# A change to a kernel

A Trainium2 kernel in Tile. Each change is traced through the code before it is run; then its result is given, and at the end why.

## The inputs

From the reference program:

~~~python
D_MODEL = 1024
BATCH = 1
SEQ = 1024
DEPTH = 1
HEAD_DIM = 64
W_FOX = (D_MODEL * 3 // 8) // HEAD_DIM * HEAD_DIM
N_HEADS_FOX = W_FOX // HEAD_DIM
CONV_CH = D_MODEL // 4
W_DIL = D_MODEL - W_FOX - CONV_CH
N_HEADS_DIL = W_DIL // HEAD_DIM
DILATION_PAIRS = ((128, 1), (512, 4), (2048, 16))
CONV_K = 31
FFN_CONV_K = 3
D_FF = ((8 * D_MODEL // 3 + 127) // 128) * 128
Q_BLOCK = 128
EPS = 1e-6
OFF_QA = 0
OFF_KA = OFF_QA + W_FOX
OFF_VA = OFF_KA + W_FOX
OFF_FA = OFF_VA + W_FOX
OFF_QB = OFF_FA + N_HEADS_FOX
OFF_KB = OFF_QB + W_DIL
OFF_VB = OFF_KB + W_DIL
OFF_GV = OFF_VB + W_DIL
OFF_GG = OFF_GV + CONV_CH
N_IN = OFF_GG + CONV_CH
kernel_name = 'hybrid_fox_dilated_conformer_convffn'
_first_inputs = setup_inputs
_narrow_inputs = setup_inputs
~~~

The reference program's inputs, by name, type and shape:

~~~text
x: float32 [1, 1024, 1024]
ln1_g: float32 [1, 1024]
w_in: float32 [1, 1024, 2822]
b_forget: float32 [1, 6]
g_out_fox: float32 [1, 384]
g_out_dil: float32 [1, 384]
conv_w: float32 [1, 31, 256]
conv_b: float32 [1, 256]
cnorm_g: float32 [1, 256]
cnorm_b: float32 [1, 256]
w_o: float32 [1, 1024, 1024]
ln2_g: float32 [1, 1024]
w_up: float32 [1, 1024, 5632]
ffn_conv_w: float32 [1, 3, 5632]
ffn_conv_b: float32 [1, 5632]
w_down: float32 [1, 2816, 1024]
g_final: float32 [1024]
~~~

## The kernel

This version passes the check below. Parts that the changes do not touch are left out, as marked.

~~~python
from itertools import chain
from contextlib import ExitStack, nullcontext
import concourse.bass as bass
import concourse.tile as tile
from concourse import mybir
from concourse._compat import with_exitstack
F32 = mybir.dt.float32
F32R = mybir.dt.float32r
BF16 = mybir.dt.bfloat16
AF = mybir.ActivationFunctionType
ALU = mybir.AluOpType
PSUM = bass.MemoryType.PSUM
P = 128
S = 1024
D = 1024
DT = D // P
NT = S // P
HALF = 512
NFOX = 6
NPAIR = 3
DFF = 2816
NFF = DFF // P
EPS = 1e-6
BIG = 1e30
WS = (2, 2, 0.6, 2, 0.6, 2, 0.6, 2)
WT = (1.4, 1.0, 1.8, 1.4, 1.4, 1.4, 2.2, 0.2)
TOTAL = sum(WS) + sum((n // 2 + 1) * w for n, w in enumerate(WT))
# ... lines 28 to 38 stand in the diff
NL = NFF - LAST
C_LN1, C_LN2, C_GF, C_GFOX, C_GDIL = 0, 8, 16, 24, 27
C_CB, C_CNG, C_CNB, C_CW = 30, 32, 34, 36
C_FW = C_CW + 62
# ... lines 43 to 46 left out
def hybrid_trunk(ctx: ExitStack, tc: tile.TileContext, xT, par, win, wvf, wo, wup, wdn,
                 tri, ident, dtab, outT):
    nc = tc.nc
    V, A, G, T = nc.vector, nc.scalar, nc.gpsimd, nc.tensor
    cp = ctx.enter_context(tc.tile_pool(name="cp", bufs=1))
    wp = ctx.enter_context(tc.tile_pool(name="wp", bufs=4))
    ap_ = ctx.enter_context(tc.tile_pool(name="ap", bufs=16))
# ... lines 54 to 62 left out
    def col(c):
        return prm[:, c:c + 1]
    def act_tile(name, dt=F32R):
        return ap_.tile([P, S], dt, tag="act", name=name, bufs=16)
    def pair_tile(name, shape=None, dt=F32R):
        return ap_.tile(shape or [P, S], dt, tag="pair", name=name, bufs=8)
    def load_w(src, kt, name, hi_eng=None):
        with tc.high_priority():
            raw = wp.tile([P, 4, P], F32, tag="raw", name=f"raw_{name}", bufs=2)
            nc.sync.dma_start(raw[:, 0:kt, :], src)
            hi = wp.tile([P, 4, P], F32R, tag="wh", name=f"wh_{name}", bufs=3)
            lo = wp.tile([P, 4, P], F32R, tag="wl", name=f"wl_{name}", bufs=3)
            if hi_eng is G:
                G.tensor_scalar(hi[:, 0:kt], raw[:, 0:kt], 1.0, 0.0, op0=ALU.mult, op1=ALU.add)
            elif hi_eng is V:
                V.tensor_copy(hi[:, 0:kt], raw[:, 0:kt])
            else:
                A.copy(hi[:, 0:kt], raw[:, 0:kt])
            G.tensor_sub(lo[:, 0:kt], raw[:, 0:kt], hi[:, 0:kt].bitcast(F32))
        return [(hi[:, j, :], lo[:, j, :]) for j in range(kt)]
    def load_chunk(src, kt, name, **kw):
        w = []
        for k0 in range(0, kt, 4):
            n = min(4, kt - k0)
            w += load_w(src[:, k0:k0 + n, :], n, f"{name}_{k0}", **kw)
        return w
# ... lines 89 to 91 left out
        T.matmul(ps, lhsT=wh, rhs=xh[:, sl], start=first, stop=False, **kw)
        T.matmul(ps, lhsT=wh, rhs=xl[:, sl], start=False, stop=False, **kw)
        T.matmul(ps, lhsT=wl, rhs=xh[:, sl], start=False, stop=last, **kw)
    def mm_gen(ps, ws, xs, sl):
        n = len(ws)
        for i in range(n):
            mm3(ps, ws[i], xs[i], sl, i == 0, i == n - 1)
            yield
    def drain(gen):
        for _ in gen:
            pass
    def mm_all(ps, ws, xs, sl):
        drain(mm_gen(ps, ws, xs, sl))
    def colsum(ps, *srcs):
        for n, o in enumerate(srcs):
            T.matmul(ps, lhsT=onf, rhs=o, start=n == 0, stop=n == len(srcs) - 1)
    def rsqrt(out, ps, n_mean, v, t):
        A.activation(t, ps, AF.Ln, scale=1.0 / n_mean, bias=epst)
        V.tensor_scalar(v, ps, -0.5 / n_mean, -0.5 * EPS, op0=ALU.mult, op1=ALU.add)
        A.activation(out, t, AF.Exp, scale=-0.5)
        V.tensor_mul(t, out, out)
# ... lines 113 to 118 stand in the diff
        A.dma_start(g1c, par[:, C_LN1:C_LN1 + DT])
        A.dma_start(prm, par)
        idf = bp.tile([P, P], F32, name="idf")
        A.dma_start(idf, ident)
        trf = bp.tile([P, P], F32, tag="tr", name="trf", bufs=1)
        A.dma_start(trf, tri)
        idb = [bp.tile([P, P], BF16, name=f"idb{r}") for r in range(2)]
        mkb = [bp.tile([P, P], BF16, name=f"mkb{r}") for r in range(2)]
        ps1 = cb_.enter_context(tc.tile_pool(name="ps1", bufs=2, space=PSUM))
        def sp_tile(name, shape=None, dt=F32):
            return bp.tile(shape or [P, S], dt, tag="sp", name=name, bufs=6)
        def y_tile(name):
            return bp.tile([P, S], F32, tag="y", name=name, bufs=4)
        def mm_ps(name):
            return ps1.tile([P, HALF], F32, tag="mm", name=name, bufs=2)
        def s_ps(name):
            return ps1.tile([P, HALF], F32, tag="sc", name=name, bufs=5)
        def pt_ps(name):
            return ps1.tile([P, HALF], F32, tag="sc", name=name, bufs=5)
        def half_rsqrt(out, ps, n_mean, name):
            v = bp.tile([P, HALF], F32, tag="ph", name=f"{name}v", bufs=2)
            t = bp.tile([P, HALF], F32, tag="pl", name=f"{name}t", bufs=2)
            rsqrt(out, ps, n_mean, v, t)
        order = (12, 14, 13, 15)
        xs = []
        acc = bp.tile([P, S], F32, tag="cbA", name="xacc", bufs=1)
# ... lines 145 to 172 left out
        r1b = cp.tile([P, S], F32, tag="rb", name="r1b", bufs=1)
# ... lines 174 to 195 left out
        def gates1():
            for dst, wi in ((us[1], 13), (gsg[1], 15)):
                w = load_chunk(win[wi], 8, f"w{wi}")
                for i in range(2):
                    ps = mm_ps(f"g{wi}_{i}")
                    drain(between(mm_gen(ps, w, xs, HS[i]), taps, 2))
# ... lines 202 to 214 left out
        def between(gen, taps, every):
            for n, x in enumerate(gen):
                if n % every == every - 1:
                    next(taps, None)
                yield x
# ... lines 220 to 231 left out
        taps = conv_taps(0)
# ... lines 233 to 240 left out
            vf = bp.tile([P, 390], F32, tag="ev", name=f"vf{t}", bufs=2)
# ... lines 242 to 256 left out
                qs = bp.tile([P, HALF], F32, tag="ev", name=f"qs{pr}_{i}", bufs=2)
# ... lines 258 to 271 left out
                ks = bp.tile([P, HALF], F32, tag="ev", name=f"ks{pr}_{i}", bufs=2)
# ... lines 273 to 292 left out
                vs = bp.tile([P, HALF], F32, tag="ev", name=f"vs{pr}_{i}", bufs=2)
# ... lines 294 to 305 left out
        def attention(pr, a, bias, fox, y, ahead):
# ... lines 307 to 374 left out
            def values(i, h, m, av, phl):
                for kk in range(2):
                    kt = 2 * m + kk
                    vt = VSp[:, kt, 2 * h:2 * h + 2, :].rearrange("p f d -> p (f d)")
                    full = m < i or kk == 0
                    o = av[:, 0:256] if full else av[:, P:256]
                    r = slice(256 * kk, 256 * kk + 256 if full else 384)
                    T.matmul(o, lhsT=vt, rhs=phl[0][:, r], start=kt == 0, stop=False)
                    T.matmul(o, lhsT=vt, rhs=phl[1][:, r], start=False, stop=kt == 2 * i + 1)
            yield from scores(0)
            yield from scores(1)
            for i, h in steps:
# ... lines 387 to 404 left out
                if i < NT // 2 - 1 and pr < 2:
                    yield from scores(2 * i + 2 + h)
                values(i, h, i, av, prev)
                tmp = bp.tile([P, 256], F32, tag="yt", name=f"yt{pr}_{i}_{h}", bufs=1)
                with tc.high_priority():
                    A.copy(tmp[ro], av[rx])
                    V.tensor_add(y[ro, 256 * i:256 * i + 256], av[ro], tmp[ro])
# ... lines 412 to 417 stand in the diff
                due += weight * units / TOTAL
                while due >= 1:
# ... lines 420 to 425 stand in the diff
        ab, z, t2, pl_ = small("lf_a"), small("lf_z"), small("lf_t"), small("lf_p")
        V.tensor_scalar(ab, fgv, -1.0, None, op0=ALU.mult)
        V.tensor_tensor(ab, ab, fgv, op=ALU.min)
        A.activation(z, ab, AF.Exp)
        V.tensor_scalar(t2, z, 2.0, None, op0=ALU.add)
        V.reciprocal(t2, t2)
        V.tensor_mul(z, z, t2)
# ... lines 433 to 436 left out
        V.scalar_tensor_tensor(pl_, pl_, 1.0, z, op0=ALU.add, op1=ALU.mult)
        V.tensor_scalar(ab, fgv, 0.0, None, op0=ALU.min)
# ... lines 439 to 458 left out
            t = cp.tile([P, S], F32, tag="rb2", name=f"cb{h}", bufs=1) if h % 2 else \
# ... lines 460 to 463 left out
        def conv_norm(i):
            q, both = [], []
            def add():
                both.append(bp.tile([P, HALF], F32, tag="ev", name=f"cs{i}", bufs=2))
                G.tensor_add(both[0], yc[0][:, HS[i]], yc[1][:, HS[i]])
# ... lines 469 to 474 left out
            def squares():
                for c in range(2):
                    q.append(bp.tile([P, HALF], F32, tag="ph" if c else "pl", name=f"cq{i}{c}", bufs=2))
                    A.activation(q[c], yc[c][:, HS[i]], AF.Square)
                G.tensor_add(q[0], q[0], q[1])
            def scale():
                ps = pt_ps(f"cvar{i}")
                colsum(ps, q[0])
                rb = bp.tile([P, HALF], F32, tag="ev", name=f"crb{i}", bufs=2)
# ... lines 484 to 491 left out
        def group_norm(ys, i, name):
            q = [bp.tile([P, HALF], F32, tag=("pl", "ph")[c % 2], name=f"{name}q{i}{c}", bufs=2)
                 for c in range(3)]
            for c in range(3):
                A.activation(q[c], ys[c][:, HS[i]], AF.Square)
            for c in range(1, 3):
                V.tensor_add(q[0], q[0], q[c])
            ps = pt_ps(f"{name}ps{i}")
            colsum(ps, q[0])
            rb = bp.tile([P, HALF], F32, tag="ev", name=f"{name}r{i}", bufs=2)
            half_rsqrt(rb, ps, 384, f"{name}{i}")
# ... lines 503 to 532 stand in the diff
        drain(taps)
        gate_mul(1)
        taps = conv_taps(1)
        st = {}
        def after(gen, acts):
            for n, _ in enumerate(gen):
                yield
                if n in acts:
                    acts[n]()
# ... lines 542 to 545 left out
        def fill3():
            acc = cp.tile([P, S], F32, tag="rb2", name="rfacc", bufs=1)
            def squares(c, *hs):
                for h in hs:
                    q = acc[:, h] if c == 0 else bp.tile([P, HALF], F32, tag="ev", name=f"rfq{h.start}{c}", bufs=2)
# ... lines 551 to 553 left out
            def norm(i):
                ps = pt_ps(f"rfps{i}")
                colsum(ps, acc[:, HS[i]])
                rb = bp.tile([P, HALF], F32, tag="ev", name=f"rf{i}", bufs=2)
                half_rsqrt(rb, ps, 384, f"rfr{i}")
                for c in range(3):
                    G.tensor_mul(yf[c][:, HS[i]], yf[c][:, HS[i]], rb)
            a, b = HS
            yield from after(proj_q(4, at[4]), {F3[0]: lambda: squares(0, a, b), F3[1]: lambda: squares(1, a),
                                                F3[2]: lambda: squares(2, a), F3[3]: lambda: norm(0)})
            yield from after(proj_v(4, at[4]), {F3[4]: lambda: squares(1, b), F3[5]: lambda: squares(2, b),
# ... lines 565 to 572 stand in the diff
        drain(between(proj_k(0, at[0]), taps, 2))
        def start(pr):
            fox = pr < 3
            y = cp.tile([P, S], F32, tag="rb2", name="y4", bufs=1) if pr == 4 else y_tile(f"y{pr}")
            (yf if fox else yd).append(y)
# ... lines 578 to 584 left out
            def ahead():
                if pr < 5:
                    drain(fills[pr])
                    mains[pr + 1] = start(pr + 1)
                    for _ in range(AHEAD[1] if pr else 1):
                        yield next(mains[pr + 1])
# ... lines 591 to 598 stand in the diff
            if pr == 1:
                for c in range(2):
                    nc.sync.dma_start(ycd[c], yc[c])
            if pr == 4:
                for c in range(2):
                    t = sp_tile(f"ycr{c}")
                    nc.sync.dma_start(t, ycd[c])
# ... lines 606 to 617 stand in the diff
        return ps2.tile([P, HALF], F32, tag="up", name=name, bufs=8)
    def cb_tile(name, shape=None, dt=F32):
        return fp.tile(shape or [P, 2, HALF], dt, tag="cb", name=name, bufs=12)
    def x_tile(name):
        return fp.tile([P, 2, HALF], F32, tag="x", name=name, bufs=4)
    def ur_tile(name, shape=None):
        return fp.tile(shape or [P, S], F32, tag="ur", name=name, bufs=2)
    ring = []
    START = "RwwwwRw"
    def raw_tile(name, shape=None):
        ring.append(START[len(ring)] if len(ring) < len(START) else ring[-7])
# ... lines 629 to 659 stand in the diff
                   21: wup[NFF + j][:, 0:4], 22: wup[NFF + j][:, 4:8]}
        def tile_(name):
            return raw_tile(f"{name}_{j}")[:, 0:n]
        def block(b):
# ... lines 664 to 670 stand in the diff
            s2 = tile_("s2")
            V.tensor_sub(s2, s1, a11)
            V.tensor_sub(a21, a11, a21)
            a12 = block(12)
# ... lines 675 to 722 stand in the diff
    def wsplit(j, n, t, nk=4, eng=G):
        with tc.high_priority():
            wcount[0] += 1
            pool, tag, b = (fp, "x", 1) if wcount[0] % 4 == 0 else (wp, "", 3)
            hi = pool.tile([P, 4, P], F32R, tag=f"{tag}wh", name=f"wh{j}_{n}", bufs=b)[:, 0:nk]
            lo = pool.tile([P, 4, P], F32R, tag=f"{tag}wl", name=f"wl{j}_{n}", bufs=b)[:, 0:nk]
            A.copy(hi, t)
            eng.tensor_sub(lo, t, hi.bitcast(F32))
        return [(hi[:, k, :], lo[:, k, :]) for k in range(nk)]
    def prod(ps, n, w, x=None, first=True, **kw):
        x = x or [comb[PROD[n], k] for k in range(4)]
# ... lines 734 to 778 stand in the diff
        free[pool] -= 1
        if pool == "a":
            return ap_.tile(shape, dt, tag="act", name=name, bufs=16), pool
# ... lines 782 to 794 stand in the diff
            (6, (0,), lambda: V.tensor_add(u2, M[6], u1)),
            (5, (2,), lambda: V.tensor_add(h1, M[5], u2)),
            (3, (3,), lambda: V.tensor_add(g1, M[3], h1)),
            (7, (2,), lambda: V.tensor_add(h0, M[7], u2)),
            (5, (4, 5), lambda: V.tensor_add(h1, M[5], h0)),
            (4, (6,), lambda: V.tensor_sub(h0, h0, M[4])),
        ]
        done = set()
        def evict():
            for n, (m, need, f) in enumerate(rules):
# ... lines 805 to 819 stand in the diff
        wc = C_FW + 3 * (NFF * v + j)
        A.activation(cc, ur, AF.Identity, scale=col(wc + 2), bias=col(C_FB + NFF * v + j))
    def conv_tap(j, ur, cc, v, d):
        wc = C_FW + 3 * (NFF * v + j)
        V.scalar_tensor_tensor(cc[:, d:], ur[:, 0:S - d], col(wc + 2 - d), cc[:, d:],
                               op0=ALU.mult, op1=ALU.add)
    def cg_tile(j):
        return cp.tile([P, S], F32, tag="rb", name=f"cg{j}", bufs=1)
    def cv_tile(j):
        cvs[j] = x_tile(f"cv{j}")
        return cvs[j].rearrange("p i s -> p (i s)")
    def store(j):
# ... lines 832 to 836 left out
        b11, b12, b21, b22 = b1[:, 0], b1[:, 1], b2[:, 0], b2[:, 1]
        tiles = []
        def diffs():
# ... lines 840 to 842 left out
            ta, tb = tiles
            V.tensor_sub(ta[:, 1], b22, b12)
            V.tensor_sub(tb[:, 0], b12, b11)
        def sums():
            ta, tb = tiles
            V.tensor_add(ta[:, 0], ta[:, 1], b11)
            nc.sync.dma_start(td[p][:, 1:3, :], ta)
        def rest():
            ta, tb = tiles
# ... lines 852 to 854 left out
    def gate(j, urg, urv):
        cg, cv = cg_tile(j), cv_tile(j)
        for ur, cc, v in ((urg, cg, 0), (urv, cv, 1)):
            conv_first(j, ur, cc, v)
            for d in (1, 2):
                conv_tap(j, ur, cc, v, d)
        A.activation(cg, cg, AF.Silu)
        V.tensor_mul(cv, cv, cg)
# ... lines 863 to 873 stand in the diff
            nc.sync.dma_start(raw[j, b], src)
        def wsums(j, n):
            a11, a12, a21, a22 = (raw.get((j, b)) for b in (11, 12, 21, 22))
            if n == 1:
                raw[j, "s1"] = raw_tile(f"s1_{j}")
                V.tensor_add(raw[j, "s1"], a21, a22)
# ... lines 880 to 884 left out
            else:
                raw[j, "s4"] = raw_tile(f"s4_{j}")
                V.tensor_sub(raw[j, "s4"], a12, raw[j, "s2"])
        SRC = {1: 11, 4: 22, 6: "s2", 7: 21, 5: "s1", 2: 12, 3: "s4"}
        def prep(g):
# ... lines 890 to 899 stand in the diff
                A.copy(M[j, "u1"], M[j, "A"])
            elif k == 2:
                ur[j] = [None, ur_tile(f"urv{j}")]
                A.copy(ur[j][1][:, HS[0]], M[j, "A"])
            elif k == 3:
                h0 = ur[j][1][:, HS[0]]
                V.tensor_add(h0, M[j, 7], h0)
                V.tensor_sub(h0, h0, M[j, 4])
            elif k == 4:
                h1 = ur[j][1][:, HS[1]]
                A.copy(h1, M[j, "A"])
                V.tensor_add(h1, M[j, 7], h1)
            elif k == 5:
                ur[j][0] = ur_tile(f"urg{j}")
# ... lines 914 to 947 stand in the diff
                g = (j - FIRST) * NP + k
                if k == 0:
                    M[j, "A"] = bank(f"mA_{j}")
                elif n in (4, 7, 2):
                    M[j, n] = bank(f"m{n}_{j}")
# ... lines 953 to 966 left out
                if nxt and k == 4:
                    wsums(j + 1, 2)
                if nxt and k == 5:
# ... lines 970 to 978 stand in the diff
                    if nxt:
                        wsums(j + 1, 4)
        evict(n_last - 1, 6)
        for n in range(1, 5):
            after(n_last - 1, n)
        for f in tail[n_last - 1]:
# ... lines 985 to 988 left out
    def feed():
        while jobs and sum(free.values()):
# ... lines 991 to 999 left out
            src = loaded[p, c][:, (i + 1) % 2 if c else 0]
            t, pool = slot_tile(f"hc{p}_{n}", [P, 2, HALF], F32R)
            hc[p, n] = t, pool
            A.copy(t[:, 0, :], src)
            (V if (i + p) % 3 else G).tensor_sub(t[:, 1, :], src, t[:, 0, :].bitcast(F32))
    def release(n):
# ... lines 1006 to 1018 stand in the diff
        k0 = 2 * prs[0]
        for m in range(4):
            ka, kb = slice(k0, k0 + nk), slice(k0 + nk, k0 + 2 * nk)
            ws = wsum(f"d{g}_{m}", {11: wdn[m][:, ka], 12: wdn[m][:, kb],
                                    21: wdn[m + 4][:, ka], 22: wdn[m + 4][:, kb]}, nk)
            if (g, m) == (0, 1):
                gate(NFF - 1, *ur_last)
# ... lines 1026 to 1032 stand in the diff
                prod(ps, n, w, x=[hc[p, n][0] for p in prs])
                with tc.high_priority():
                    if n == 1 and g == 0:
                        A.copy(u2, ps)
                    for c in {1: (c11, u2), 2: (c11,), 3: (c12,), 4: (), 5: (c12, c22), 6: (u2,), 7: (c21, c22)}[n]:
                        if (n, g) != (1, 0) or c is not u2:
# ... lines 1039 to 1049 left out
    for j in range(NL):
        raw = x_tile(f"hr{j}").rearrange("p i s -> p (i s)")
        nc.sync.dma_start(raw, hd[j])
        hh, hl = (slot_tile(f"h{n}{j}", [P, S], F32R)[0] for n in "hl")
# ... lines 1054 to 1058 left out
    for e in range(DT):
        wt = slot_tile(f"wl{e}", [P, 2, 4, P], F32R)[0]
        raw = raw_tile(f"rl{e}")[:, 0:NL]
        nc.sync.dma_start(raw, wdn[e][:, LAST:NFF, :])
        A.copy(wt[:, 0, 0:NL], raw)
# ... lines 1064 to 1071 stand in the diff
        rsqrt(rf_, ps[:, 0:QW], D, fa[:, 2, :], fa[:, 3, :])
# ... lines 1073 to 1079 stand in the diff
                else:
                    G.tensor_mul(o[:, e4, :], x_, rf_)
            nc.sync.dma_start(outT[4 * g:4 * g + 4, :, qsl].rearrange("e p s -> p e s"), o)
    todo = None
    free.update(a=12, c=8)
    for q in range(QN):
        qsl = slice(QW * q, QW * q + QW)
# ... lines 1087 to 1090 left out
        for e in range(DT):
            dl.append(bank(f"dl{q}_{e}"))
            if q == 0:
                for k in range(NL - 1):
                    mm3(dl[e][:, 0:QW], wl_[e][k], hlast[k], qsl, k == 0, False)
        for e in range(DT):
# ... lines 1097 to 1103 stand in the diff
                if e > 0:
                    sq = fs[:, e % 4, :]
                A.activation(sq, x_, AF.Square)
                if 0 < e < (DT - 1 if q == QN - 1 else DT):
                    (V if q == QN - 1 and e > 5 else G).tensor_add(facc, facc, sq)
            if e % 4 == 3 or (q, e) == (QN - 1, DT - 2):
# ... lines 1110 to 1112 left out
        todo = (q, fa, [sq] if q == QN - 1 else [])
    finish(*todo)
def kernel(x, ln1_g, w_in, b_forget, g_out_fox, g_out_dil, conv_w, conv_b, cnorm_g, cnorm_b,
# ... lines 1116 to 1119 left out
    def arr(a):
        return np.asarray(a, dtype=np.float32)
    def cols(v):
        return arr(v).reshape(-1, P).T
    def chunks(w):
        k, n = w.shape
        return np.ascontiguousarray(w.reshape(k // P, P, n // P, P).transpose(2, 1, 0, 3))
    wi = arr(w_in)[0]
    blocks = [wi[:, 0:384], wi[:, 384:768], wi[:, 1158:1542], wi[:, 1542:1926],
              wi[:, 2310:2566], wi[:, 2566:2822], wi[:, 1926:2310]]
    win = chunks(np.concatenate(blocks, axis=1))
    wvf = np.ascontiguousarray(wi[:, 768:1158].reshape(4, 2, P, 390).transpose(0, 2, 1, 3))
    wo = chunks(arr(w_o)[0])
    wup = chunks(arr(w_up)[0])
    wdn = chunks(arr(w_down)[0])
    order = [2 * p + r for g in PARTS for r in range(2) for p in g] + list(range(LAST, NFF))
    wdn = np.ascontiguousarray(wdn[:, :, order, :])
    par = np.concatenate([
        cols(ln1_g), cols(ln2_g), cols(g_final), cols(g_out_fox), cols(g_out_dil),
        cols(conv_b), cols(cnorm_g), cols(cnorm_b),
        arr(conv_w)[0].T.reshape(2, P, 31).transpose(1, 0, 2).reshape(P, 62),
        arr(ffn_conv_w)[0].T.reshape(44, P, 3).transpose(1, 0, 2).reshape(P, 132),
# ... lines 1142 to 1144 left out
    xT = np.ascontiguousarray(arr(x)[0].T.reshape(DT, P, S))
# ... lines 1146 to 1148 left out
    mult = ((delta >= 0) & (delta <= 128)).astype(np.int64) \
# ... lines 1150 to 1161 left out
~~~

## The check

Each version is built for the chip and then run in the instruction-level simulator with its race detector on. The run must end, and the outputs must be finite and agree with the reference within bounds. A version can fail by a data race, a semaphore race, a deadlock, NaN or inf, wrong values, a read of memory that it has not written, or a refusal by the build. The simulator fills memory that was never written with NaN and refuses most reads of bytes that still belong to an earlier tile. Tile gives a tile its slot at its first write; tiles of one tag take their slots in the order in which the code first writes them, while other ready work may be reordered; a deadlock over slots is found when the kernel is built.

## Change 1, to the kernel above

~~~diff
--- before.py
+++ after.py
@@ -28,11 +28,9 @@
 AHEAD = (3, 1, 1), 2
 F1 = (9, 12, 14, 18, 21, 23, 27, 30)
 F3 = (2, 4, 6, 14, 1, 6, 10)
-N2 = 2
 FE = (0, 6, 6, 5)
 ORD = (1, 6, 7, 5, 4, 2, 3)
 UORD = (1, 6, 5, 3, 2, 7, 4)
-PORD = (7, 3, 6, 5, 4)
 PARTS = ((0, 1, 2), (3, 4, 5), (6, 7, 8))
 NPR = sum(len(g) for g in PARTS)
 LAST = 2 * NPR
@@ -113,6 +111,10 @@
         V.tensor_mul(t, t, v)
         V.scalar_tensor_tensor(out, t, 1.5, out, op0=ALU.add, op1=ALU.mult)
     HS = [slice(0, HALF), slice(HALF, S)]
+    xh_ = [[], []]
+    def X(e, i, sl=slice(0, HALF)):
+        return xh_[i][e // 2][:, e % 2, sl]
+    YORD = (6, 7, 0, 1, 2, 3, 4, 5)
     with ExitStack() as cb_:
         bp = cb_.enter_context(tc.tile_pool(name="bp", bufs=1))
         g1c = bp.tile([P, DT], F32, name="g1c")
@@ -412,6 +414,7 @@
                 if (i % 2, h) == (1, 1):
                     todo.pop()()
                     divide(i)()
+                    a.get("half", lambda i: None)(i // 2)
         def mix(main, fill, units):
             due = 0.0
             for weight in main:
@@ -420,6 +423,7 @@
                     due -= 1
                     next(fill, None)
         at = {pr: {} for pr in range(6)}
+        r2b_ = []
         def small(name):
             return bp.tile([P, NT * NFOX], F32, name=name)
         fgv = fg.rearrange("p t h -> p (t h)")
@@ -503,30 +507,30 @@
             for c in range(3):
                 V.tensor_mul(ys[c][:, HS[i]], ys[c][:, HS[i]], rb)
         yf, yd = [], []
-        yhl = [None] * DT
-        def split(dst, src, g=None, parts=(slice(0, S),)):
-            if yhl[dst] is None:
-                yhl[dst] = act_tile(f"yh{dst}"), act_tile(f"yl{dst}")
-            h, l = yhl[dst]
-            for sl in parts:
+        yhl = [[None, None] for _ in range(DT)]
+        def split(dst, src, g=None, halves=(0, 1)):
+            for i in halves:
+                t = ap_.tile([P, 2, HALF], F32R, tag="act", name=f"y{dst}_{i}", bufs=16)
+                yhl[dst][i] = t
                 if g is None:
-                    A.copy(h[:, sl], src[:, sl])
-                    G.tensor_sub(l[:, sl], src[:, sl], h[:, sl].bitcast(F32))
+                    A.copy(t[:, 0], src[:, HS[i]])
+                    G.tensor_sub(t[:, 1], src[:, HS[i]], t[:, 0].bitcast(F32))
                 else:
-                    A.activation(h[:, sl], src[:, sl], AF.Identity, scale=col(g))
-                    V.scalar_tensor_tensor(l[:, sl], src[:, sl], col(g), h[:, sl].bitcast(F32),
+                    A.activation(t[:, 0], src[:, HS[i]], AF.Identity, scale=col(g))
+                    V.scalar_tensor_tensor(t[:, 1], src[:, HS[i]], col(g), t[:, 0].bitcast(F32),
                                            op0=ALU.mult, op1=ALU.subtract)
-        x1 = []
-        def x1_tile(e):
-            x1.append(pair_tile(f"x1_{e}", dt=F32))
-            nc.sync.dma_start(x1[e], xT[e])
-        def out1(e):
-            x1_tile(e)
-            w = load_chunk(wo[e][:, 6:8], 2, f"woc_{e}") + load_chunk(wo[e][:, 0:3], 3, f"wof_{e}")
-            for i in range(2):
-                ps = mm_ps(f"oc_{e}_{i}")
-                yield from mm_gen(ps, w, [yhl[k] for k in (6, 7, 0, 1, 2)], HS[i])
-                V.tensor_add(x1[e][:, HS[i]], ps, x1[e][:, HS[i]])
+        def y_part(part, i):
+            ts = [yhl[k][i] for k in YORD[4 * part:4 * part + 4]]
+            return [(t[:, 0, :], t[:, 1, :]) for t in ts]
+        def out(e, i, part):
+            if part == 0:
+                if e % 2 == 0:
+                    xh_[i].append(pair_tile(f"x1_{i}_{e}", [P, 2, HALF], F32))
+                nc.sync.dma_start(X(e, i), xT[e][:, HS[i]])
+            w = load_w(wo[e][:, 4 * part:4 * part + 4], 4, f"wo{e}_{i}_{part}")
+            ps = mm_ps(f"oc{e}_{i}_{part}")
+            yield from mm_gen(ps, w, y_part(part, i), slice(0, HALF))
+            V.tensor_add(X(e, i), ps, X(e, i))
         rdd = [[dram.tile([8, P], F32, name=f"rdd{pr}_{f}") for f in range(2)] for pr in range(6)]
         ycd = [dram.tile([P, S], F32, name=f"ycd{c}") for c in range(2)]
         gates1()
@@ -565,8 +569,17 @@
                                                 F3[6]: lambda: norm(1)})
             yield from proj_k(4, at[4])
         def last_fill():
-            for e in range(3):
-                yield from out1(e)
+            for part in range(2):
+                for e in range(DT):
+                    yield from out(e, 0, part)
+                    if part:
+                        acc = r2b_[0][:, HS[0]]
+                        q = bp.tile([P, HALF], F32, tag="ev", name=f"xq{e}", bufs=2) if e else acc
+                        A.activation(q, X(e, 0), AF.Square)
+                        if e:
+                            V.tensor_add(acc, acc, q)
+                    elif e == 0:
+                        r2b_.append(cp.tile([P, S], F32, tag="rb", name="r2b", bufs=1))
         drain(between(proj_q(0, at[0]), taps, 2))
         st["cd"] = decay_sums()
         at[0]["V"] = VS[0]
@@ -591,8 +604,13 @@
             return attention(pr, at[pr], bias, fox, y, ahead)
         fills = [proj(1, at[1]), fill1(), proj(3, at[3]), fill3(), proj(5, at[5]), last_fill()]
         mains = {0: start(0)}
+        def dil_half(i):
+            group_norm(yd, i, "rd")
+            for c in range(3):
+                split(3 + c, yd[c], C_GDIL + c, [i])
+        at[5]["half"] = dil_half
         for pr in range(6):
-            mix(mains[pr] if pr else between(mains[pr], taps, 2), fills[pr], (30, 32, 49, 48, 48, 30)[pr])
+            mix(mains[pr] if pr else between(mains[pr], taps, 2), fills[pr], (30, 32, 49, 48, 48, 66)[pr])
             drain(fills[pr])
             if pr == 0:
                 drain(taps)
@@ -606,12 +624,15 @@
                     split(6 + c, t)
                 for c in range(3):
                     split(c, yf[c], C_GFOX + c)
-        for i in range(2):
-            group_norm(yd, i, "rd")
-            for c in range(3):
-                split(3 + c, yd[c], C_GDIL + c, [HS[i]])
-        for e in range(3, DT):
-            drain(out1(e))
+        for e in range(2):
+            drain(out(e, 1, 0))
+        r2b = r2b_[0]
+        ps = pt_ps("r2ps0")
+        colsum(ps, r2b[:, HS[0]])
+        half_rsqrt(r2b[:, HS[0]], ps, D, "r20")
+        for e in range(2, DT):
+            drain(out(e, 1, 0))
+        y_last = [yhl[k][1] for k in YORD[4:8]]
     fp = ctx.enter_context(tc.tile_pool(name="fp", bufs=1, reuse_waits="tile"))
     ps2 = ctx.enter_context(tc.tile_pool(name="ps2", bufs=8, space=PSUM, reuse_waits="tile"))
     def bank(name):
@@ -629,31 +650,18 @@
         if ring[-1] == "R":
             return wp.tile(shape or [P, 4, P], F32, tag="raw", name=name, bufs=2)
         return fp.tile(shape or [P, 4, P], F32, tag="rw2", name=name, bufs=5)
-    def load_res(src, kt, name):
-        with tc.high_priority():
-            raw = fp.tile([P, 4, P], F32, tag="rw2", name=f"raw_{name}", bufs=5)[:, 0:kt]
-            nc.sync.dma_start(raw, src)
-            t = cb_tile(f"res_{name}", [P, 2, 4, P], F32R)
-            hi, lo = t[:, 0, 0:kt], t[:, 1, 0:kt]
-            A.copy(hi, raw)
-            G.tensor_sub(lo, raw, hi.bitcast(F32))
-        return [(hi[:, j, :], lo[:, j, :]) for j in range(kt)]
     tb = [x_tile(f"tb{k}") for k in range(4)]
-    acc2 = ur_tile("acc2")
     sq2 = ur_tile("sq2", [P, 2, HALF])
-    r2b = cp.tile([P, S], F32, tag="rb", name="r2b", bufs=1)
     r2vt = cp.tile([P, 2, HALF], F32, tag="rb2", name="r2vt", bufs=1)
     comb = {}
     def half_pair(name, pool, dt=F32):
         if pool == "a":
             return ap_.tile([P, 2, HALF], dt, tag="act", name=name, bufs=16)
         return cb_tile(name, None, dt)
-    def comb_tile(b, k, pool):
-        comb[b, k] = half_pair(f"{b}_{k}", pool, F32R)
-    def comb_split(b, k, src, eng):
-        t = comb[b, k]
+    def comb_split(b, k, src):
+        t = comb[b, k] = half_pair(f"{b}_{k}", place[b, k], F32R)
         A.copy(t[:, 0, :], src)
-        eng.tensor_sub(t[:, 1, :], src, t[:, 0, :].bitcast(F32))
+        V.tensor_sub(t[:, 1, :], src, t[:, 0, :].bitcast(F32))
     def wsum(j, src=None, n=4):
         if src is None:
             src = {11: wup[j][:, 0:4], 12: wup[j][:, 4:8],
@@ -664,7 +672,7 @@
             t = tile_(f"a{b}")
             nc.sync.dma_start(t, src[b])
             return t
-        with tc.high_priority() if j not in (0, 1) else nullcontext():
+        with tc.high_priority():
             a11, a21, a22 = block(11), block(21), block(22)
             s1 = tile_("s1")
             V.tensor_add(s1, a21, a22)
@@ -675,48 +683,6 @@
             s4 = tile_("s4")
             V.tensor_sub(s4, a12, s2)
         return {1: a11, 2: a12, 3: s4, 4: a22, 5: s1, 6: s2, 7: a21}
-    wod = {}
-    def out2(e, i):
-        ps = bank(f"o2_{e}_{i}")
-        if i == 0 and e < 2:
-            w = load_chunk(wo[e][:, 3:6], 3, f"od{e}")
-        else:
-            if e not in wod:
-                wod[e] = load_res(wo[e][:, 3:6], 3, f"od{e}")
-            w = wod[e]
-        mm_all(ps, w, yhl[3:6], HS[i])
-        x_ = x1[e][:, HS[i]]
-        V.tensor_add(x_, ps, x_)
-        q = acc2[:, HS[i]] if e == 0 else r2vt[:, 1, :] if e == DT - 1 else sq2[:, e % 2, :]
-        if i == 0:
-            V.tensor_mul(q, x_, x_)
-        else:
-            A.activation(q, x_, AF.Square)
-        if 0 < e < (DT - 1 if i else DT):
-            (V if i == 0 or e > 4 else G).tensor_add(acc2[:, HS[i]], acc2[:, HS[i]], q)
-    def norm2(i):
-        ps = bank(f"r2ps{i}")
-        colsum(ps, acc2[:, HS[i]], *([r2vt[:, 1, :]] if i else []))
-        with tc.high_priority():
-            rsqrt(r2b[:, HS[i]], ps, D, r2vt[:, 0, :], r2vt[:, 1, :])
-    for e in range(DT):
-        out2(e, 0)
-    ws0 = wsum(0)
-    r1w = load_res(wup[1][:, 0:4], 4, "u1a"), load_res(wup[1][:, 4:8], 4, "u1b")
-    for b in ("b11", "b21"):
-        for k in range(4):
-            comb_tile(b, k, "a")
-    g1 = [half_pair(f"g1_{k}", "aacc"[k]) for k in range(4)]
-    for e in range(DT):
-        out2(e, 1)
-        if e == N2:
-            norm2(0)
-        A.activation(g1[e % 4][:, e // 4, :], x1[e][:, HS[1]], AF.Identity, scale=col(C_LN2 + e))
-    for r, b in enumerate(("b11", "b21")):
-        for k in range(4):
-            V.scalar_tensor_tensor(tb[k][:, r, :], x1[4 * r + k][:, HS[0]], col(C_LN2 + 4 * r + k),
-                                   r2b[:, HS[0]], op0=ALU.mult, op1=ALU.mult)
-            comb_split(b, k, tb[k][:, r, :], G if k % 2 else V)
     PROD = {1: "b11", 2: "b21", 3: "b22", 4: "t4", 5: "t1", 6: "t2", 7: "t3"}
     FULL = slice(0, HALF)
     wcount = [0]
@@ -734,45 +700,8 @@
         x = [(t[:, 0, :], t[:, 1, :]) for t in x]
         for k in range(len(w)):
             mm3(ps, w[k], x[k], FULL, first and k == 0, k == len(w) - 1, **kw)
-    def early(j, ws, w, then=lambda: None):
-        X, X2 = bank(f"x{j}"), bank(f"xx{j}")
-        prod(X, 1, w[0])
-        then()
-        prod(X2, 2, w[1])
-        return dict(m={1: X, 2: X2}, ws=ws)
-    pre = {0: early(0, ws0, [wsplit(0, n, ws0[n]) for n in (1, 2)], lambda: norm2(1)),
-           1: early(1, None, r1w)}
-    pre[2] = early(2, None, [load_res(wup[2][:, k:k + 4], 4, f"u2_{k}") for k in (0, 4)])
-    b11, b21 = [[tb[k][:, r, :] for k in range(4)] for r in range(2)]
-    b12, b22 = [[g1[k][:, r, :] for k in range(4)] for r in range(2)]
-    g2 = [half_pair(f"g2_{k}", "a") for k in range(4)]
-    t3, t2 = [[g2[k][:, r, :] for k in range(4)] for r in range(2)]
-    r2h = r2b[:, HS[1]]
-    COMB = (("t3", "aacc"), ("t2", "cccc"), ("b22", "cccc"), ("t1", "aaaa"), ("t4", "aacc"))
-    for b, pools in COMB:
-        for k in range(4):
-            comb_tile(b, k, pools[k])
-    for k in range(4):
-        (G if k % 2 else V).tensor_sub(t3[k], b22[k], b12[k])
-    for k in range(4):
-        V.tensor_mul(t3[k], t3[k], r2h)
-        G.tensor_mul(b22[k], b22[k], r2h)
-        comb_split("t3", k, t3[k], V)
-        comb_split("b22", k, b22[k], G)
-    for k in range(4):
-        V.tensor_add(t2[k], t3[k], b11[k])
-        comb_split("t2", k, t2[k], V)
-    t1, t4 = b12, b21
-    for k in range(4):
-        V.tensor_sub(t1[k], b22[k], t2[k])
-        comb_split("t1", k, t1[k], V)
-    for k in range(4):
-        G.tensor_sub(t4[k], t2[k], b21[k])
-        comb_split("t4", k, t4[k], V if k % 2 else G)
     free = {"a": 0, "c": 0}
-    place = {("b11", k): "a" for k in range(4)} | {("b21", k): "a" for k in range(4)}
-    for b, pools in COMB:
-        place |= {(b, k): pools[k] for k in range(4)}
+    place = {(b, k): "c" if b in ("t2", "t3", "t4") else "a" for b in PROD.values() for k in range(4)}
     def slot_tile(name, shape, dt=F32):
         pool = max(free, key=lambda p: free[p])
         assert free[pool] > 0
@@ -782,13 +711,13 @@
         return cb_tile(name, shape, dt), pool
     td = [dram.tile([P, 7, HALF], F32, tag=f"td{p}", name=f"td{p}") for p in range(NPR)]
     hd = [dram.tile([P, S], F32, tag=f"hd{p}", name=f"hd{p}") for p in range(NL)]
-    def up(j, pre=None, order=UORD, then=lambda n: None):
-        ws = pre["ws"] if pre else wsum(j)
+    def up(j, then):
+        ws = wsum(j)
         urg, urv = ur_tile(f"urg{j}"), ur_tile(f"urv{j}")
         sc = cp.tile([P, 2, HALF], F32, tag="rb2", name=f"sc{j}", bufs=1)
         u1, u2 = sc[:, 0, :], sc[:, 1, :]
         h0, h1, g0, g1 = urv[:, HS[0]], urv[:, HS[1]], urg[:, HS[0]], urg[:, HS[1]]
-        M = dict(pre["m"]) if pre else {}
+        M = {}
         rules = [
             (1, (), lambda: A.copy(u1, M[1])),
             (2, (0,), lambda: V.tensor_add(g0, M[2], u1)),
@@ -805,15 +734,13 @@
                 if n not in done and m in M and done.issuperset(need):
                     f()
                     done.add(n)
-        for n in PORD if pre else order:
+        for n in UORD:
             w = wsplit(j, n, ws[n])
             M[n] = bank(f"m{n}_{j}")
             prod(M[n], n, w)
             evict()
             then(n)
         assert len(done) == len(rules)
-        if j < NFF - 1:
-            gate(j, urg, urv)
         return urg, urv
     cvs = {}
     def conv_first(j, ur, cc, v):
@@ -863,11 +790,30 @@
         for f in store(j):
             f()
     SORD = (1, 4, 6, 7, 5, 2, 3)
-    FIRST, FRONT = 3, 3
+    FIRST, FRONT = 4, 3
     NP = len(SORD)
+    ur, gated, tail = {}, {}, {}
+    def after(j, n, new=None):
+        urg, urv = ur[j]
+        if n == 0:
+            gated[j] = (new or cg_tile)(j), cv_tile(j)
+        cg, cv = gated[j]
+        if n == 0:
+            conv_first(j, urv, cv, 1)
+            conv_tap(j, urv, cv, 1, 1)
+        elif n == 1:
+            conv_first(j, urg, cg, 0)
+            conv_tap(j, urv, cv, 1, 2)
+        elif n == 2:
+            conv_tap(j, urg, cg, 0, 1)
+        elif n == 3:
+            conv_tap(j, urg, cg, 0, 2)
+        elif n == 4:
+            A.activation(cg, cg, AF.Silu)
+            V.tensor_mul(cv, cv, cg)
+            tail[j] = store(j)
     def pipeline(n_last):
-        wts, hl, M, ur, raw = {}, {}, {}, {}, {}
-        tail = {}
+        hl, M, raw = {}, {}, {}
         def load(j, b):
             src = {11: wup[j][:, 0:4], 12: wup[j][:, 4:8], 21: wup[NFF + j][:, 0:4], 22: wup[NFF + j][:, 4:8]}[b]
             raw[j, b] = raw_tile(f"a{b}_{j}")
@@ -890,10 +836,6 @@
             j, n = FIRST + g // NP, SORD[g % NP]
             if j < n_last:
                 hl[g] = wsplit(j, n, raw[j, SRC[n]], eng=G if (g - FRONT) % NP in (4, 5) else V)
-        def tile_of(j):
-            if j not in ur:
-                ur[j] = [None, None]
-            return ur[j]
         def evict(j, k):
             if k == 0:
                 M[j, "u1"] = cp.tile([P, HALF], F32, tag="rb2", name=f"u1_{j}", bufs=1)
@@ -914,34 +856,18 @@
                 V.tensor_add(ur[j][0][:, HS[0]], M[j, 2], M[j, "u1"])
             elif k == 6:
                 A.copy(ur[j][0][:, HS[1]], M[j, "A"])
-        gated = {}
-        def after(j, n):
-            urg, urv = ur[j]
-            if n == 0:
-                gated[j] = (cg_tile(j), cv_tile(j))
-            cg, cv = gated[j]
-            if n == 0:
-                conv_first(j, urv, cv, 1)
-                conv_tap(j, urv, cv, 1, 1)
-            elif n == 1:
-                conv_first(j, urg, cg, 0)
-                conv_tap(j, urv, cv, 1, 2)
-            elif n == 2:
-                conv_tap(j, urg, cg, 0, 1)
-            elif n == 3:
-                conv_tap(j, urg, cg, 0, 2)
-            elif n == 4:
-                A.activation(cg, cg, AF.Silu)
-                V.tensor_mul(cv, cv, cg)
-                tail[j] = store(j)
         for b in (11, 21, 22):
             load(FIRST, b)
+        yield
         for n in (1, 2, 3):
             wsums(FIRST, n)
+            yield
         load(FIRST, 12)
         wsums(FIRST, 4)
         for g in range(FRONT):
+            yield
             prep(g)
+        yield
         for j in range(FIRST, n_last):
             nxt = j + 1 < n_last
             for k, n in enumerate(SORD):
@@ -970,9 +896,9 @@
                     load(j + 1, 12)
                     wsums(j + 1, 3)
                 prep(g + FRONT)
-                if j > FIRST and k < 4:
+                if k < 4:
                     after(j - 1, k + 1)
-                if j > FIRST and k >= 4 and tail.get(j - 1):
+                if k >= 4 and tail.get(j - 1):
                     tail[j - 1].pop(0)()
                 if k == 6:
                     after(j, 0)
@@ -1006,13 +932,146 @@
         for k in range(4):
             free[place[PROD[n], k]] += 1
         feed()
-    up(0, pre[0])
-    for j in range(1, FIRST):
-        pre[j]["ws"] = wsum(j)
-        up(j, pre[j])
+    HT = ((0, 0), (1, 0), (0, 1), (1, 1), (2, 0), (2, 1), (3, 0), (3, 1))
+    slots = [("o", e, 0) for e in range(DT)] + [(j, i, q) for j, i in HT for q in range(4)]
+    pro = pipeline(NFF - 1)
+    raws, ws_, ps_ = {}, {}, {}
+    acc2 = r2b[:, HS[1]]
+    g1 = [half_pair(f"g1_{k}", "c") for k in range(4)]
+    b11, b21 = [[tb[k][:, r, :] for k in range(4)] for r in range(2)]
+    b12, b22 = [[g1[k][:, r, :] for k in range(4)] for r in range(2)]
+    def slot_load(s):
+        j, i, q = slots[s]
+        src = wo[i][:, 4:8] if j == "o" else wup[j + NFF * (q % 2)][:, 4 * (q // 2):4 * (q // 2) + 4]
+        raws[s] = raw_tile(f"d{s}")
+        nc.sync.dma_start(raws[s], src)
+    def slot_prep(s):
+        ws_[s] = wsplit("s", s, raws.pop(s), eng=G if s < 11 or s % 4 == 3 else V)
+    def slot_mm(s):
+        j, i, q = slots[s]
+        w = ws_.pop(s)
+        if j == "o":
+            ps_[s] = bank(f"o{i}")
+            prod(ps_[s], 0, w, x=y_last)
+        elif i == 0:
+            ps_[j, q] = bank(f"p{j}_{q}")
+            prod(ps_[j, q], 1 if q < 2 else 2, w, skip_group_check=True)
+        else:
+            prod(ps_[j, q % 2], 5 if q < 2 else 3, w, first=False, skip_group_check=True)
+    def slot_evict(s):
+        j, i, q = slots[s]
+        if j == "o":
+            x = X(i, 1)
+            V.tensor_add(x, ps_[s], x)
+            A.activation(acc2 if i == 0 else r2vt[:, 1] if i == DT - 1 else sq2[:, i % 2], x, AF.Square)
+            return 1
+        if q < 2:
+            return 0
+        if (i, q) == (0, 2):
+            ur[j] = [cp.tile([P, S], F32, tag=t, name=f"ur{j}{t}", bufs=1) for t in ("rb2", "rb")] if j == 1 else                 [ur_tile(f"ur{j}_{c}") for c in range(2)]
+        u = ur[j][q - 2][:, HS[i]]
+        if i == 0:
+            A.copy(u, ps_[j, q])
+            V.tensor_add(u, ps_[j, q - 2], u)
+            return 1
+        A.copy(u, ps_[j, q - 2])
+        return 0
+    def scaled(dst, e, i):
+        V.scalar_tensor_tensor(dst, X(e, i), col(C_LN2 + e), r2b[:, HS[i]], op0=ALU.mult, op1=ALU.mult)
+    def jobs_():
+        for r, b in enumerate((b11, b21)):
+            for k in range(4):
+                def f(r=r, b=b, k=k):
+                    scaled(b[k], 4 * r + k, 0)
+                    comb_split(("b11", "b21")[r], k, b[k])
+                yield 0, 2, f
+        def norm():
+            ps = bank("r2ps1")
+            colsum(ps, acc2, r2vt[:, 1, :])
+            rsqrt(r2b[:, HS[1]], ps, D, r2vt[:, 0, :], r2vt[:, 1, :])
+        yield 9, 4, norm
+        for k in range(4):
+            def f(k=k):
+                scaled(b12[k], k, 1)
+                V.tensor_sub(b12[k], b12[k], b11[k])
+                comb_split("t1", k, b12[k])
+            yield 0, 3, f
+        for k in range(4):
+            def f(k=k):
+                scaled(b22[k], 4 + k, 1)
+                comb_split("b22", k, b22[k])
+            yield 0, 2, f
+        def combos(k):
+            V.tensor_sub(b22[k], b22[k], b12[k])
+            comb_split("t2", k, b22[k])
+            yield 2
+            V.tensor_sub(b11[k], b22[k], b11[k])
+            comb_split("t3", k, b11[k])
+            yield 2
+            V.tensor_sub(b21[k], b22[k], b21[k])
+            comb_split("t4", k, b21[k])
+            yield 2
+        def conv(j, new=None):
+            for n in range(5):
+                after(j, n, new)
+                yield 2
+        def stored(j):
+            for f in tail[j]:
+                f()
+                yield 2
+        def x_cg(j):
+            return x_tile(f"cg{j}").rearrange("p i s -> p (i s)")
+        for first, gen in ((0, combos(0)), (0, combos(1)), (21, conv(0, x_cg)), (0, combos(2)), (0, combos(3)),
+                           (25, conv(1, x_cg)), (0, stored(1)), (0, pro_steps()), (33, conv(2))):
+            while True:
+                got = []
+                def f(gen=gen, got=got):
+                    got.append(next(gen, None))
+                    return got[0]
+                yield first, None, f
+                if got[0] is None:
+                    break
+    def pro_steps():
+        for n in range(5):
+            next(pro)
+            yield 1
+    def spread():
+        todo = jobs_()
+        job = next(todo)
+        for s in range(FRONT):
+            slot_load(s)
+        for s in range(FRONT):
+            slot_prep(s)
+            slot_load(s + FRONT)
+        units = 0
+        for s in range(len(slots)):
+            units = min(units, 2) + 4
+            slot_mm(s)
+            if s:
+                units -= slot_evict(s - 1)
+            if 3 <= s < 2 + DT - 1:
+                V.tensor_add(acc2, acc2, sq2[:, (s - 2) % 2])
+                units -= 1
+            n = s + FRONT
+            if n < len(slots):
+                slot_prep(n)
+                units -= n >= 11 and n % 4 != 3
+                if n + FRONT < len(slots):
+                    slot_load(n + FRONT)
+            else:
+                next(pro)
+                units -= 1
+            while units > 0 and job and job[0] <= s:
+                u = job[2]()
+                units -= (job[1] if job[1] is not None else u) or 0
+                job = next(todo, None)
+        assert job is None
+        slot_evict(len(slots) - 1)
+        after(FIRST - 1, 0)
+        drain(pro)
     with tc.manual_schedule(engines={nc.vector.engine, nc.scalar.engine, nc.gpsimd.engine}):
-        pipeline(NFF - 1)
-    ur_last = up(NFF - 1, then=release)
+        spread()
+    ur_last = up(NFF - 1, release)
     us_ = [cp.tile([P, 2, HALF], F32, tag="rb2", name="u2_0", bufs=1)]
     for g, prs in enumerate(PARTS):
         nk = len(prs)
@@ -1026,7 +1085,7 @@
                 ln_exp_set()
                 us_.append(ur_tile("u2_1", [P, 2, HALF]))
             u2 = us_[m // 2][:, m % 2, :]
-            c11, c12, c21, c22 = [x1[m + 4 * r][:, HS[i]] for r in range(2) for i in range(2)]
+            c11, c12, c21, c22 = [X(m + 4 * r, i) for r in range(2) for i in range(2)]
             for n in ORD:
                 w = wsplit(f"d{g}_{m}", n, ws[n], nk)
                 ps = bank(f"d{n}_{g}_{m}")
@@ -1064,8 +1123,12 @@
         V.tensor_sub(wt[:, 1, 0:NL], raw, wt[:, 0, 0:NL].bitcast(F32))
         wl_.append([(wt[:, 0, k, :], wt[:, 1, k, :]) for k in range(NL)])
     QW, QN = 256, S // 256
+    def half_of(q):
+        c = QW * q % HALF
+        return QW * q // HALF, slice(c, c + QW)
     def finish(q, fa, sq):
         qsl = slice(QW * q, QW * q + QW)
+        hsl = half_of(q)
         ps = bank(f"fps{q}")
         colsum(ps[:, 0:QW], fa[:, 0, :], *sq)
         rf_ = fa[:, 1, :]
@@ -1073,7 +1136,7 @@
         for g in range(2):
             o = slot_tile(f"fo{q}_{g}", [P, 4, QW])[0]
             for e4 in range(4):
-                x_ = x1[4 * g + e4][:, qsl]
+                x_ = X(4 * g + e4, *hsl)
                 if e4 < 3 - (g and q == QN - 1):
                     V.scalar_tensor_tensor(o[:, e4, :], x_, col(C_GF + 4 * g + e4), rf_,
                                            op0=ALU.mult, op1=ALU.mult)
@@ -1097,7 +1160,7 @@
             ps = dl[e][:, 0:QW]
             for k in range(NL - 1 if q == 0 else 0, NL):
                 mm3(ps, wl_[e][k], hlast[k], qsl, k == 0, k == NL - 1)
-            x_ = x1[e][:, qsl]
+            x_ = X(e, *half_of(q))
             with tc.high_priority() if q == QN - 1 else nullcontext():
                 V.tensor_add(x_, ps, x_)
                 sq = facc
~~~

### Trace

1. Hunks in order.
   - Constants: `N2` and `PORD` go.
   - `xh_`, `X`, `YORD`: x1 becomes half tiles, tag "pair" (8 slots).
   - `split`, `out`, `last_fill`, `dil_half`: y becomes 16 half tiles in "act" (16 slots). Half 0 of the output projection runs as fill, and `r2b` (cp, tag "rb", `bufs=1`) is first written there.
   - The `load_res`, `out2`, `norm2`, `early` and COMB blocks go.
   - `place`: b11, b21, b22, t1 in "a"; t2, t3, t4 in "c".
   - `up` is simplified, `after` is hoisted, `FIRST` becomes 4, and `pipeline` becomes a generator.
   - New `slots`, `slot_*`, `jobs_` and `spread` run under `manual_schedule` for Vector, Scalar and GpSimd.
   - `X` replaces `x1` in the down projection and the tail.

2. Are all x halves present? `out(e, i, 0)` appends one tile per even e, so 4 tiles per half and 8 in "pair". `X(7,1)` is `xh_[1][3][:,1]`. Half 0 gets both parts in `last_fill`; half 1 gets part 0 after the loop and part 1 in slots 0..7 from `y_last` (YORD[4:8] = 2,3,4,5, half 1). Each is written by the DMA before the add, so this closes.

3. Is the algebra kept? The removed code gave t3 = b22-b12, t2 = t3+b11, t1 = b22-t2 = b12-b11, t4 = t2-b21. The new code stores b12-b11 as t1, then `b22-b12` = t2, `b22-b11` = t3 and `b22-b21` = t4. These are equal.
   For tiles j=0..3, bank (j,0) holds W1·b11, and `first=False` with n=5 adds W1·(b12-b11). With n=3, W2·b22 follows, giving W1·b12+W2·b22. The Trainium skill's PSUM page says a matmul without the first flag adds where the bit is set, and the i=0 product set it. Values close.

4. Do "act" and "cb" have room? "act": b11 and b21 take 8 of the 12 slots released by y, t1 takes 4, and b22 takes those of `y_last` after slot 7. "cb": 4 g1 plus 12 combos in 12 slots. Only t4_2, t2_3, t3_3, t4_3 reuse g1 slots. The last needs g1_3, whose last read, `V.tensor_sub(b21[k], b22[k], b21[k])` at k=3, is written before that split. Both close.

5. The unit budget fixes the written order, so it is run by hand. Slots: 8 "o", then 32, 40 in all. Each trip does `units = min(units, 2) + 4`, then `slot_mm(s)`, `slot_evict(s-1)`, the prep, and last the jobs.
   - s=0: 4; two b11 jobs, 0 left.
   - s=1: 4-1=3; two jobs, -1. b11 complete.
   - s=2: 3-1=2; one job, 0.
   - s=3,4,5: 4-1-1=2; one job each. b21 complete at s=5, ahead of slots 8 and 10 that read `comb`.
   - s=6,7,8: `norm` is held by `yield 9, 4, norm`; units 2, 4, 4.
   - s=9: 2+4=6, n=12 costs 1, 5; norm 4 leaves 1; t1_0 costs 3, -2.
   - s=10: 2-1=1; t1_1, -2.
   - s=11: 2, evict(10) 1, n=14 costs 1, 0; no job.
   - s=12: 4-1=3 (n=15 is free); t1_2, 0.
   - s=13: 4-1=3; t1_3, 0.
   - s=14: 4-1=3; b22_0 leaves 1; b22_1, -1.
   - s=15: 3-1(evict 14)-1(n=18)=1; b22_2, -1.
   - s=16: `slot_evict(15)` first, leaving 2; then b22_3.
   The `comb` names exist in time: t1 before slot 16, b22 before slot 18.

6. Which buffers do the evictions of slots 14 and 15 open? HT puts (1,0) at slots 12..15. `slot_evict(14)` has (i,q)=(0,2) and j=1, so `ur[1]` is made of cp tiles with tags ("rb2", "rb"), both `bufs=1`.
   - `ur[1][0]`, tag "rb2", is first written at s=15. Its slot holds `r2vt`, last read by norm at s=9. That closes.
   - `ur[1][1]`, tag "rb", is first written by `A.copy(u, ps_[j, q])` of `slot_evict(15)` at s=16. Its slot holds `r2b`.

7. Is `r2b` finished by then? Readers include `scaled(..., 0)` at s=0..5, and `scaled(..., 1)` in the t1 and b22 jobs. Step 5 puts b22_3 in the jobs of s=16, after `slot_evict(15)` in the same trip. Its `scaled(b22[3], 7, 1)` reads `r2b[:, HS[1]]`, so the release of `r2b` depends on that Vector instruction.
   The chain: Scalar's `A.copy(u, ...)` waits for the only "rb" slot. Vector's `V.tensor_add(u, ps_[j, q - 2], u)` of the same eviction waits for that copy. `scaled(b22[3], 7, 1)` stands after that add on Vector, and the slot waits for it. Vector is among the `manual_schedule` engines, so its written order is kept, and the Trainium skill gives its queue as strict FIFO. Could a second slot break the ring? `r1b`, `r2b`, `cg` and `ur1rb` all say `bufs=1`; there is one. The ring is closed.

8. Correction check on the count: could b22_3 run at s=15? It needs units above 0 after b22_2, and they are at -1. At s=14 the value after b22_1 is -1 as well. So the order holds.

9. Remaining places.
   - "ur": `sq2` is last read at s=8, `ur0` is written from s=11. conv(0) ends at s=23, before `ur2` at s=27. conv(2) starts at s=33 with three units of work and ends at s=34, before `ur3` at s=35. These close.
   - "x": cv0 and cg0 take tb0 and tb1 after combos(0) and (1); cv1 and cg1 follow combos(2) and (3). These close.
   - PSUM: `r2ps1` is released at norm, so p1_3 finds a bank.
   - `pro`: five steps by `pro_steps`, three in s=37..39, eight yields in all. This agrees.
   - `store`'s first lines are left out; nothing is concluded from them.

10. Weighing: values, pool counts and most slot hand-overs hold. The hand-over of "rb" from `r2b` to `ur[1][1]` does not: the new tile's first write is written one job ahead of the old tile's last read, on engines whose order is fixed. It depends on no timing. The forecast is a deadlock over a slot, found when the kernel is built; the remaining doubt is whether `manual_schedule` keeps written order strictly.

Verdict before the run: it deadlocks (chance of passing: 13 in 100).

### Result

The version deadlocked.

~~~text
DeadlockException: Deadlock detected!
Tile d26_6359 (needed by I-6360, InstDMACopy from kernel.py::947) is waiting for a slot of tag 'raw' of pool 'wp' (bufs=2); all of that tag's slots are held by d19_6182, d21_6237.
Tile d27_6381 (needed by I-6382, InstDMACopy from kernel.py::947) is waiting for a slot of tag 'rw2' of pool 'fp' (bufs=5); all of that tag's slots are held by d20_6206, d22_6261, d23_6283, d24_6309, d25_6332.
Tile ur1rb_6230 (needed by I-6255, InstTensorCopy from kernel.py::974) is waiting for a slot of tag 'rb' of pool 'cp' (bufs=1); all of that tag's slots are held by r2b_4792.
If the tiles on a line above must be live at the same time, raise bufs= for their tag or give some of them another tag.
  line 1221, in kernel: with tile.TileContext(nc) as tc:
~~~

## Trying a fix

Step 7 found it: `ur1rb_6230`, needed by I-6255, cannot take the single "rb" slot from `r2b_4792`, since b22_3 is written later. At two units per t1 job, b22_3 falls in s=14. Likely the "ur" hand-over to j=3 slips similarly; `conv(2)` therefore goes before `pro_steps()`.

~~~diff
--- before.py
+++ after.py
@@ -996,5 +996,5 @@
                 V.tensor_sub(b12[k], b12[k], b11[k])
                 comb_split("t1", k, b12[k])
-            yield 0, 3, f
+            yield 0, 2, f
         for k in range(4):
             def f(k=k):
@@ -1023,5 +1023,5 @@
             return x_tile(f"cg{j}").rearrange("p i s -> p (i s)")
         for first, gen in ((0, combos(0)), (0, combos(1)), (21, conv(0, x_cg)), (0, combos(2)), (0, combos(3)),
-                           (25, conv(1, x_cg)), (0, stored(1)), (0, pro_steps()), (33, conv(2))):
+                           (25, conv(1, x_cg)), (0, stored(1)), (33, conv(2)), (0, pro_steps())):
             while True:
                 got = []
~~~

The last `r2b` read precedes `slot_evict(15)` by two trips. If `store(1)` returns three functions, `conv(2)` finishes its `ur[2]` reads at s=34, before `slot_evict(34)`. The pipeline's raw tiles then begin at s=36, after every slot weight is prepared, and its eight steps still end by s=39. The doubt is the left-out `store` lines, and a further slot conflict or bound in code the first deadlock never reached. Chance of passing: 77 in 100.

The patched version gave wrong values.

~~~text
output 0 (1, 1024, 1024): relative error 1.403e+00 (under 2e-2 is asked for); farthest at (0, 505, 808): -12.701719284057617 for 7.361527442932129
~~~

### A second try, on top of the first

The first fault is gone: the build completes and the run ends. The first try's patch held, and another fault that the deadlock hid now shows: output 0 has relative error 1.403e+00, farthest at (0, 505, 808). Change 1 pairs `YORD[4 * part:4 * part + 4]`, so y tiles 6, 7, 0, 1 for part 0 and 2, 3, 4, 5 for part 1, with `wo[e][:, 4 * part:4 * part + 4]`, weight blocks 0 to 3 and 4 to 7. The "o" slots pair `y_last` with `wo[i][:, 4:8]` likewise. The old `out1` matched blocks 6:8 with y 6, 7 and 0:3 with y 0, 1, 2, but `chunks(arr(w_o)[0])` keeps natural order. Both readers need contiguous blocks in YORD order, so the cure is one reordering in `kernel`, as `wdn` has.

~~~diff
--- before.py
+++ after.py
@@ -1193,5 +1193,5 @@
     win = chunks(np.concatenate(blocks, axis=1))
     wvf = np.ascontiguousarray(wi[:, 768:1158].reshape(4, 2, P, 390).transpose(0, 2, 1, 3))
-    wo = chunks(arr(w_o)[0])
+    wo = np.ascontiguousarray(chunks(arr(w_o)[0])[:, :, [6, 7, 0, 1, 2, 3, 4, 5], :])
     wup = chunks(arr(w_up)[0])
     wdn = chunks(arr(w_down)[0])
~~~

After the reordering, block k of `wo` belongs to y tile YORD[k], so both parts and both halves multiply matching pairs. Shape, dtype and the whole device schedule stay the same, so no slot or race risk is added. The combinations b12-b11, t2, t3, t4 and the squares of all eight tiles recount correctly. The remaining doubt is a second wrong value that this one masks, in or behind left-out lines. Chance of passing: 92 in 100.

The patched version passed the check.

The run passes, which bears out the `wo` reordering; the patched version was not run on a chip. The two tries together cure both shown faults; for the first, the t1 jobs are budgeted one unit lower. That margin rests on the count; writing `slot_evict(15)` after the four b22 jobs would not. The move of `conv(2)`, partly guessed from the left-out `store` lines, was not tested alone, so its need is unproven.

## Why change 1 failed

Two rules decide the case. First, a tile of a `bufs=1` tag can be written only after every read of the tile it replaces, and engines under `tc.manual_schedule` keep their written order. A read written behind work that waits for the slot therefore closes a ring. Before the change the printed prologue stood outside `manual_schedule`, its reads of `r2b` were written before `up(0)`, and `ur_tile` gave those tiles tag "ur".

Second, a sum over blocks keeps its value only if each weight block meets its own operand. Order among the pairs is free, but it must be the same on both sides. Before the change `out1` and `out2` named matching blocks, so natural order in `kernel` was right. The change reordered only the y side, and the build and the race detector do not compare values.

On a chip. The build stops while the instructions are being ordered, so no program exists and nothing reaches a chip.

The trace in hindsight. The forecast was right. Step 7, on step 5's count (which recounts correctly), decided it; the message settles step 10's doubt about written order.

Step 3, "Values close": too wide. Its algebra of the combinations holds, but the x values that feed it did not, as the first try's wrong output and the pass of the patched version show. Step 10's "values" is therefore false.

Step 9, "ends at s=34": false. `pro_steps()` stands ahead of `conv(2)`; even with `stored(1)` empty, the fifth step of `conv(2)` falls at s=35. With three store steps, likely from `diffs`, `sums`, `rest`, only one step of `conv(2)` runs before `slot_evict(34)` writes `ur[3]`. That would be another deadlock, over "ur"; it was not run alone. The patched version moves `conv(2)` ahead.

To carry over. When a hand-ordered schedule reuses a slot, run the job budget to the trip where the new tile is first written and check that no read of the old tile stands, on an engine that keeps its order, behind work that waits for that slot. When operands are reordered, check the paired weights on the host side.
